# A change to a kernel

A Trainium2 kernel in raw Bass. Each change is traced through the code before it is run; then its result is given, and at the end why.

## The inputs

From the reference program:

~~~python
D_MODEL = 1024
BATCH = 1
SEQ = 512
DEPTH = 2
N_MIXERS = 2
N_META = 16
N_S5_LAYERS = (DEPTH + N_MIXERS - 1) // N_MIXERS
N_ATTN_LAYERS = DEPTH // N_MIXERS
S5_GROUP = 16
S5_GROUPS = D_MODEL // S5_GROUP
S5_STATE = 64
DT_MIN = 1e-3
DT_MAX = 1e-1
DA_HEADS = 8
DA_HEAD_DIM = D_MODEL // DA_HEADS // 2
DA_V_DIM = 2 * DA_HEAD_DIM
ROPE_THETA = 10000.0
Q_BLOCK = 128
D_FF = 256 * ((int(8 * D_MODEL / 3) + 255) // 256)
CONV_WIDTH = 3
EPS = 1e-6
kernel_name = "hybrid_s5_diffattn_convffn"
~~~

The reference program's inputs, by name, type and shape:

~~~text
x: float32 [1, 512, 1024]
meta_tokens: float32 [16, 1024]
norm_mix_gain: float32 [2, 1024]
norm_ffn_gain: float32 [2, 1024]
s5_a_re: float32 [1, 64, 64]
s5_a_im: float32 [1, 64, 64]
s5_log_dt: float32 [1, 64]
s5_b_re: float32 [1, 64, 64, 16]
s5_b_im: float32 [1, 64, 64, 16]
s5_c_re: float32 [1, 64, 16, 64]
s5_c_im: float32 [1, 64, 16, 64]
s5_d: float32 [1, 1024]
s5_w_glu: float32 [1, 1024, 2048]
s5_b_glu: float32 [1, 2048]
attn_w_qkv: float32 [1, 1024, 3072]
attn_lambda: float32 [1, 4, 64]
attn_subln_gain: float32 [1, 128]
attn_w_o: float32 [1, 1024, 1024]
ffn_w_up: float32 [2, 1024, 5632]
ffn_conv_w: float32 [2, 3, 5632]
ffn_conv_b: float32 [2, 5632]
ffn_w_down: float32 [2, 2816, 1024]
final_norm_gain: float32 [1024]
~~~

## The kernel

This version passes the check below. Parts that the changes do not touch are left out, as marked.

~~~python
import math
from contextlib import ExitStack
import numpy as np
import concourse.bass as bass
from concourse import mybir
F32 = mybir.dt.float32
F32R = mybir.dt.float32r
ACT = mybir.ActivationFunctionType
ALU = mybir.AluOpType
AX = mybir.AxisListType
P = 128
D = 1024
CT = D // P
META = 16
SEQ = 512
L = META + SEQ
FF = 2816
FT = FF // P
EPS = 1e-6
G, NST, GC = 64, 64, 16
T = 8
NK = L // T
# ... lines 23 to 47 left out
SCALE = HD ** -0.5
# ... lines 49 to 56 left out
MID = NK // 2
# ... lines 58 to 75 left out
        self.eng, self.sem, self.base, self.k = eng, sem, 0, 0
# ... lines 77 to 86 left out
def build(nc, inp, out):
# ... lines 88 to 90 left out
    with ctx:
        def sem(name):
            return ctx.enter_context(nc.semaphore(name))
# ... lines 94 to 105 left out
        actH = at("actH", [P, FT, L], F32R)
        O_ACTL = top[0]
        actL = at("actL", [P, FT, L], F32R)
# ... lines 109 to 114 left out
        PV = at("PV", [P, PV_COLS], F32)
# ... lines 116 to 158 left out
        ident, swap64, swap32, mask = (cst[:, i * P:(i + 1) * P] for i in range(4))
        sgn, nsgn = cst[:, 512:513], cst[:, 513:514]
        ps = ctx.enter_context(nc.psum_tensor("ps", [P, 8, 512], F32))
# ... lines 162 to 202 left out
        def split_hi(act, n, slot, half, nk=8):
# ... lines 204 to 206 left out
            nc.scalar.activation(wH[:, slot, 0:nk], raw[:, slot % 2, 0:nk], ACT.Copy).then_inc(w_hi, 1)
        def split_lo(pool, n, slot, nk=8):
            pool.wait_ge(w_hi, n + 1)
            nc.gpsimd.tensor_tensor(wL[:, slot, 0:nk], raw[:, slot % 2, 0:nk], wH[:, slot, 0:nk].bitcast(F32),
                                    ALU.subtract).then_inc(w_lo, 1)
# ... lines 212 to 225 left out
        def s5(name, shape, region, dt=F32):
            words = -(-int(np.prod(shape[1:])) // 8) * 8
            o = regions[region][0]
            regions[region][0] += words
            assert regions[region][0] <= regions[region][1], (name, words, regions)
            return nc.alloc_sbuf_tensor_at(name, list(shape), dt, offset=WORDS0 + 4 * o)
# ... lines 232 to 235 left out
        X2 = at("X2", [NK, T, D], F32, offset=o_x2)
        TT = s5("TT", [P, 2, T, BG, GC], 0)
        Z2 = s5("Z2", [NK, T, P], 0)
        WBT = s5("WBT", [P, BG, P], 0)
        rt1 = s5("rt1", [P, BG, NK], 0)
        rt2 = s5("rt2", [P, BG, NK], 0)
        Sst = s5("Sst", [P, BG, NK], 0)
        U = s5("U", [P, 2, BG, NK], 0)
        F1b = s5("F1b", [P, BG, T, GC], 0)
        regions[0][0] = max(regions[0][0], o_x2 + 8192)
        o_bn = regions[1][0]
        Bn = at("Bn", [G, 2, D], F32, offset=o_bn)
        Cn = at("Cn", [P, CT, 2, NST], F32, offset=o_bn + 2048)
        Dg = at("Dg", [G, GC, G], F32, offset=o_bn + 3072)
        E = s5("E", [P, 2, BG, T + 1, GC], 1)
        tmpE = s5("tmpE", [P, BG * (T + 1) * GC], 1)
        T1 = s5("T1", [P, 2, BQ, MID + 40], 1)
        T2 = s5("T2", [P, 2, BQ, MID + 40], 1)
        assert regions[1][0] - o_bn >= 4096
        FP1 = s5("FP1", [P, T + 1, NP], 1)
        FP2 = s5("FP2", [P, T + 1, NP], 1)
        F1a = s5("F1a", [P, BG, T, GC], 3)
        F2a = s5("F2a", [P, BG, T, GC], 2)
        F2b = s5("F2b", [P, BG, T, GC], 3)
        F1, F2 = (F1a, F1b), (F2a, F2b)
        Bst = s5("Bst", [P, G, GC], 2)
        Bsw = s5("Bsw", [P, G, GC], 2)
        Q1 = s5("Q1", [P, G, GC], 2)
        Q2 = s5("Q2", [P, G, GC], 2)
        xb = s5("xb", [NK, 2, T, P], 4)
        xg = s5("xg", [NK, BG, T, GC], 2)
        KD = s5("KD", [GC, BG * 15 * GC], 6)
        Kp = KD[:, :].rearrange("p (t g c) -> p t g c", g=BG, c=GC)
        R = s5("R", [P, 2, BG, NK], 5)
        P1 = s5("P1", [P, T + 1, NP], 6)
        P2 = s5("P2", [P, T + 1, NP], 1)
        TAB = s5("TAB", [P, 2, NP, 13], 2)
        TA, TB = TAB[:, :, :, 0:8], TAB[:, :, :, 8:13]
        TA1, TA2, TB1, TB2 = TA[:, 0], TA[:, 1], TB[:, 0], TB[:, 1]
        an = s5("an", [G, 2, 2, NST], 1)
        gain = s5("gain", [G, GC], 0)
        gd8 = s5("gd8", [CT, 2, P], 6)
# ... lines 278 to 283 stand in the diff
        pw = at("pw", [P, 4, NP], F32, offset=O_ACTH + D)
        dtb = at("dtb", [P, G], F32, offset=O_ACTH + D + 8 * G)
        sm = at("sm", [P, 32, NP], F32, offset=O_ACTH + D + 16 * G)
        tmpP = at("tmpP", [P, 1024], F32, offset=O_ACTL)
        tmpQ = at("tmpQ", [P, 1152], F32, offset=O_ACTL + 1024)
        eps_col = tiny[:, 0:1]
        nlam = tiny[:, 1:2]
        lam_s = tiny[:, 2:4]
        lam_e = tiny[:, 4:6]
        mn, esum = tiny[:, 8:10], tiny[:, 12:14]
        ratio = tiny[:, 14:15]
        inv = tiny[:, 16:26].rearrange("p (i c) -> p i c", c=2)
        hsq, hrt, hinv = (tiny[:, 32:37], tiny[:, 58:63]), tiny[:, 40:45], tiny[:, 48:53]
        sub_gain = tiny[:, 56:57]
        ysum = tiny[:, 64:72].rearrange("p (t c) -> p t c", c=2)
        ytot, yrt, yinv = tiny[:, 96:100], tiny[:, 100:104], tiny[:, 104:108]
        lam = tiny[:, 128:384]
        s_const = sem("s_const")
        s_x2 = [sem(f"s_x2{i}") for i in range(4)]
        s_an = sem("s_an")
        s_bn = sem("s_bn")
        s_cn = sem("s_cn")
        s_vec = sem("s_vec")
        s_dt = sem("s_dt")
        ones_set = sem("ones_set")
        pro_ps = sem("pro_ps")
        pro_act = sem("pro_act")
        dve_seq = sem("dve_seq")
        pool_seq = sem("pool_seq")
        act_seq = sem("act_seq")
        xb_in = [sem(f"xb_in{i}") for i in range(2)]
        an_read = sem("an_read")
        f_ready = sem("f_ready")
        dg_set = sem("dg_set")
        s_gd = sem("s_gd")
        g8_in = sem("g8_in")
        g8_ps = sem("g8_ps")
        mask16_set = sem("mask16_set")
        f1_set = sem("f1_set")
        xg_set = sem("xg_set")
        dd_set = sem("dd_set")
        f7_set = sem("f7_set")
        t_set = sem("t_set")
        t_mirrored = sem("t_mirrored")
        r_set = sem("r_set")
        s_half = sem("s_half")
        xt_ps = sem("xt_ps")
        xt_out = sem("xt_out")
        u_ps = sem("u_ps")
        u_set = sem("u_set")
        f_set = sem("f_set")
        ft_ps = sem("ft_ps")
        wbt_set = sem("wbt_set")
        e_set = sem("e_set")
        k_ps = sem("k_ps")
        k_copied = sem("k_copied")
        tt_in = [sem(f"tt_in{i}") for i in range(2)]
        v_ps = sem("v_ps")
        v_read = sem("v_read")
        z_scanned = sem("z_scanned")
        s_set = sem("s_set")
        y_ps = sem("y_ps")
        gelu_set = sem("gelu_set")
# ... lines 347 to 352 stand in the diff
        h_new = [sem(f"h_new{i}") for i in range(4)]
        hg_hi = [sem(f"hg_hi{i}") for i in range(3)]
        hg_lo = [sem(f"hg_lo{i}") for i in range(3)]
        sq_sum = [sem(f"sq_sum{i}") for i in range(3)]
        stat_ps = [sem(f"stat_ps{i}") for i in range(3)]
        stat_sqrt = [sem(f"stat_sqrt{i}") for i in range(3)]
        up_free = [sem(f"up_free{i}") for i in range(2)]
        conv_gate = [sem(f"conv_gate{i}") for i in range(2)]
        silu_set = [sem(f"silu_set{i}") for i in range(2)]
        act_set = [sem(f"act_set{i}") for i in range(2)]
        act_hi = [sem(f"act_hi{i}") for i in range(2)]
        act_lo = [sem(f"act_lo{i}") for i in range(2)]
        pro_act_dt = sem("pro_act_dt")
        pro_dve_a = sem("pro_dve_a")
        pv_set = sem("pv_set")
        x_sqrt = sem("x_sqrt")
        xr_set = sem("xr_set")
        kp_zero = sem("kp_zero")
        ta_set = sem("ta_set")
        tb_squared = sem("tb_squared")
        powers = sem("powers")
        q_set = sem("q_set")
        cs_in = sem("cs_in")
        lam_in = sem("lam_in")
        fgain_in = sem("fgain_in")
        lam_sum = sem("lam_sum")
        lam_exp = sem("lam_exp")
        rope_sw = sem("rope_sw")
        rope_ps = sem("rope_ps")
        qk_set = sem("qk_set")
        v_norm = sem("v_norm")
        v_turned = sem("v_turned")
        v_set = sem("v_set")
        v_zero = sem("v_zero")
        mask_set = sem("mask_set")
        head_in = sem("head_in")
        mask0_in = sem("mask0_in")
        sc_ps = sem("sc_ps")
        row_ps = sem("row_ps")
# ... lines 392 to 448 left out
        def _(sp):
# ... lines 450 to 454 left out
            def load_xb(b):
# ... lines 456 to 461 left out
                sp.dma_start(xb[2:NK, par], inp["x"][0][:, b * P:(b + 1) * P]
                             .rearrange("(k j) d -> k j d", j=T)).then_inc(xb_in[par], 16)
            def load_x2(q):
                j = slice(2 * q, 2 * q + 2)
                sp.dma_start(X2[0:2, j], inp["meta_tokens"].rearrange("(k j) d -> k j d", j=T)[:, j]).then_inc(s_x2[q], 16)
                sp.dma_start(X2[2:NK, j], inp["x"][0].rearrange("(k j) d -> k j d", j=T)[:, j]).then_inc(s_x2[q], 16)
# ... lines 468 to 517 left out
        def _(pe):
# ... lines 519 to 522 left out
            for i in range(2):
                mm = nc.tensor.transpose(ps[:, 1, i * G:(i + 1) * G], an[:, i].rearrange("g a n -> g (a n)"), ident[0:G, 0:G])
# ... lines 525 to 532 left out
            for t in range(CT):
                mm = nc.tensor.transpose(ps[:, 4 + t // 4, (t % 4) * P:(t % 4 + 1) * P],
                                         Cn[:, t].rearrange("p a n -> p (a n)"), ident)
# ... lines 536 to 538 left out
            for i in range(2):
                mm = nc.tensor.transpose(ps[:, 1, 256 + i * CT:256 + (i + 1) * CT], gd8[:, i], ident[0:CT, 0:CT])
            mm.then_inc(g8_ps, 1)
            def x_transposes(b):
# ... lines 543 to 546 left out
                for j in range(T):
                    mm = nc.tensor.transpose(ps[:, x_bank(b) + j // 4, (j % 4) * NK:(j % 4 + 1) * NK],
                                             xb[:, b % 2, j], ident[0:NK, 0:NK])
                mm.then_inc(xt_ps, 1)
            def u_transposes(b):
# ... lines 552 to 556 left out
                for g in range(BG):
                    mm = nc.tensor.transpose(ps[:, u_bank(b) + g // 4, (g % 4) * NK:(g % 4 + 1) * NK],
                                             xg[:, g].rearrange("k j c -> k (j c)"), ident[0:NK, 0:NK])
                mm.then_inc(u_ps, 1)
            def input_weights(b):
# ... lines 562 to 568 left out
                for g in range(BG):
                    o = ps[:, f_bank(b) + g // 4, (g % 4) * P:(g % 4 + 1) * P]
                    nc.tensor.matmul(o, F1[b % 2][:, g].rearrange("p j c -> p (j c)"), ident, is_transpose=True,
                                     start=True, stop=False)
                    mm = nc.tensor.matmul(o, F2[b % 2][:, g].rearrange("p j c -> p (j c)"), ident, start=False, stop=True)
# ... lines 574 to 576 left out
            def kernel_products(b):
# ... lines 578 to 590 left out
                for e in range(2):
                    for q in range(BQ):
                        mm = nc.tensor.matmul(k_at(q, e)[:, 0:GC], ident[:, (2 * q + e) * GC:(2 * q + e + 1) * GC],
                                              dd[:, b], start=False, stop=True)
                mm.then_inc(k_ps, 1)
            def inject(b):
                pe.wait_ge(wbt_set, b + 1)
                pe.wait_ge(u_set, b + 1)
                for r in range(2):
                    for q in range(BQ):
                        for e in range(2):
                            mm = nc.tensor.matmul(
                                ps[64 * e:64 * e + 64, 2 + r, q * NK:(q + 1) * NK],
                                WBT[:, 2 * q + r, 64 * e:64 * e + 64], U[:, b % 2, 2 * q + e],
                                start=True, stop=True)
                mm.then_inc(v_ps, 1)
            def y_at(q, e):
                return ps[0:NK, 6 + e, q * P:(q + 1) * P]
            def state_outputs(b):
                pe.wait_ge(s_set, b + 1)
                if b + 1 < CT:
                    pe.wait_ge(wbt_set, b + 2)
                else:
                    pe.wait_ge(gelu_set, b)
                for q in range(BQ):
                    for r in range(2):
                        for e in range(2):
                            half = slice(64 * e, 64 * e + 64)
                            nc.tensor.matmul(y_at(q, e), Sst[half, r * BQ + q], E[half, b % 2, 2 * q + r, 1:T + 1],
                                             start=q == 0 and r == 0, stop=False)
            def direct_outputs(b):
                pe.wait_ge(tt_in[b % 2], (b // 2 + 1) * T * 16)
                for q in range(BQ):
                    for e in range(2):
                        mm = nc.tensor.matmul(y_at(q, e), U[:, b % 2, 2 * q + e], TT[:, b % 2, :, 2 * q + e],
                                              start=False, stop=q == BQ - 1)
                mm.then_inc(y_ps, 1)
            def z_transposes(b):
                pe.wait_ge(gelu_set, b + 1)
                if b:
                    pe.wait_ge(z_lo, b)
                else:
                    pe.wait_ge(pv_set, 1)
                for j in range(T):
# ... lines 635 to 640 stand in the diff
                    pe.wait_ge(w_hi, n + 1)
                    pe.wait_ge(w_lo, n + 1)
                    if n == 0:
                        pe.wait_ge(k_copied, CT)
                    elif n == 1:
                        pe.wait_ge(s_half, CT)
                    elif n < 4:
                        pe.wait_ge(z_lo, CT)
                    else:
                        pe.wait_ge(glu_free, n // 2 + FREE)
                for k in range(k0, k1):
                    if n == 0:
                        pe.wait_ge(z_lo, k + 1)
                    for w, x, s0, s1 in ((wH, actH, True, False), (wH, actL, False, False), (wL, actH, False, True)):
                        for b, (t0, tw) in enumerate(ALL):
                            mm = nc.tensor.matmul(ps[:, bank + b, 0:tw], w[:, n % 4, k, :], x[:, k, t0:t0 + tw],
                                                  start=k == 0 and s0, stop=k == 7 and s1)
                if k1 == 8:
                    mm.then_inc(w_used, 1)
            x_transposes(0)
            input_weights(0)
            pe.wait_ge(s_vec, 16 * 8)
            for t, rows in enumerate((P, P, 96, 49)):
                mm = nc.tensor.transpose(ps[:, 0, t * P:t * P + rows], vstage[0:rows, t], ident[0:rows, 0:rows])
            mm.then_inc(pro_ps, 1)
            u_transposes(0)
            kernel_products(0)
            for b in range(CT):
                inject(b)
                if b == CT - 1:
                    glu_part(0, 0, CT - 3)
                if b:
# ... lines 673 to 681 stand in the diff
                if b + 1 < CT:
                    kernel_products(b + 1)
            def stat_products(i):
                pe.wait_ge(sq_sum[i], CT)
                for b in range(2):
                    mm = nc.tensor.matmul(ps[:, STAT[i] + b, 0:264], ones[:, :], acc[:, 264 * b:264 * b + 264],
                                          start=True, stop=True)
                mm.then_inc(stat_ps[i], 1)
            def hg_ready(i):
                def ready(kt):
                    pe.wait_ge(hg_hi[i], kt + 1)
                    pe.wait_ge(hg_lo[i], kt + 1)
                return ready
            def glu():
# ... lines 696 to 701 stand in the diff
                for n in range(2, 16):
                    glu_part(n, 0, CT)
            def ffn(l, spans, spans_down):
                nu, nd = (U_UP0, U_DN0) if l == 0 else (U_UP1, U_DN1)
                def pair(p, q, first=False):
                    if not first:
                        pe.wait_ge(up_free[l], p + FREE)
                    for c in range(2):
                        if first and q and c:
                            pe.wait_ge(stat_sqrt[2 * l], 1)
                        unit_products(pe, p * 2 + (nu + c), 2 * q + c, 4 * (1 - q) + 2 * c, hgH, hgL, spans,
                                      0, 8, True, True, hg_ready(2 * l) if p0(p) and c == 0 else None)
                p0 = lambda p: isinstance(p, int) and p == 0
                if l == 0:
                    pe.wait_ge(glu_free, CT + FREE)
                pair(0, 0, first=True)
                stat_products(2 * l)
                pair(1, 1, first=True)
                with pe.Fori(0, FT // 2 - 1) as i:
                    for q in range(2):
                        pair(i * 2 + (2 + q), q)
                if l == 1:
                    down_by_token()
                    return
                pe.wait_ge(up_free[l], FT + FREE)
                with pe.Fori(0, 2) as i:
                    for m in range(4):
                        pe.wait_ge(h_new[1], (i * 4 + (m - 1) if m else i * 3) + FREE)
                        for kc in range(3):
                            def ready(kt):
                                pe.wait_ge(act_hi[l], kt + 1)
                                pe.wait_ge(act_lo[l], kt + 1)
                            nk = (8, 8, 6)[kc]
                            unit_products(pe, i * 12 + (nd + 3 * m + kc), (3 * m + kc) % 4, 4 + 2 * (m % 2), actH, actL,
                                          spans_down, 8 * kc, nk, kc == 0, kc == 2, ready if m == 0 else None)
            def down_by_token():
                def residual(t):
                    for ct in range(CT):
                        nc.tensor.matmul(ps[:, 2 * t + ct // 4, (ct % 4) * P:(ct % 4 + 1) * P],
                                         hT[:, ct, META + t * P:META + (t + 1) * P], ident,
                                         is_transpose=True, start=ct % 4 == 0, stop=False)
                def products(kt, t, halves, last=False):
                    n = U_DN1 + kt
                    tok = slice(META + t * P, META + (t + 1) * P)
                    for x, ws in ((actH, (wH, wL)), (actL, (wH,))):
                        for w in ws:
                            for c in halves:
                                mm = nc.tensor.matmul(ps[:, 2 * t + c, :], x[:, kt, tok],
                                                      w[:, n % 4, 4 * c:4 * c + 4], start=False,
                                                      stop=last and w is ws[-1] and x is actL)
# ... lines 752 to 797 left out
            def v_transposes(h):
                pe.wait_ge(v_norm, h + 1 + FREE)
                bank = unit_bank(3 * h + 2)
                for t, (t0, tn) in enumerate(TILES):
                    o = ps[0:tn, bank + 1, 0:P] if t == 0 else ps[:, bank, (t - 1) * P:t * P]
                    mm = nc.tensor.transpose(o, vt[:, t0:t0 + tn], ident)
                if h == HEADS - 1:
                    mm = nc.tensor.transpose(ps[:, bank + 1, P:2 * P], v0T[:, :].rearrange("p h q -> p (h q)"), ident)
# ... lines 806 to 844 left out
            def turn_head(h):
# ... lines 846 to 849 left out
                for t in range(NQ):
                    mm = nc.tensor.transpose(turned(h)[:, t * P:(t + 1) * P], On[:, t], ident)
                if h == HEADS - 2:
                    mm = nc.tensor.transpose(ps[:, 1, 0:P], On[:, NQ], ident)
                mm.then_inc(ot_ps, 1)
            def attend(n):
# ... lines 856 to 863 left out
                for t in range(n_tiles(i)):
                    k0 = TILES[t][0]
                    mm = nc.tensor.transpose(probs_at(i)[:, t * P:(t + 1) * P], Ab[:, k0:k0 + P], ident)
# ... lines 867 to 974 left out
        def _(act):
# ... lines 976 to 988 left out
            nc.scalar.activation(rho[:, :], sm[:, 9], ACT.Exp, scale=8.0)
# ... lines 990 to 993 left out
            def gather(b):
# ... lines 995 to 999 left out
                for j in range(T):
                    ins = nc.scalar.activation(xg[:, :, T - 1 - j], xb[:, b % 2, j].rearrange("k (g c) -> k g c", g=BG),
                                               ACT.Copy, scale=ssq[:, 0, j:j + 1])
                ins.then_inc(xg_set, 1)
            def u_out(b):
                act.wait_ge(u_ps, b + 1)
                if b >= 2:
                    act.wait_ge(y_ps, b - 1)
                for h in range(2):
                    ins = nc.scalar.activation(U[:, b % 2, 4 * h:4 * h + 4],
                                               ps[:, u_bank(b) + h, 0:4 * NK].rearrange("p (g k) -> p g k", g=4), ACT.Copy)
                ins.then_inc(u_set, 1)
            def squares(q):
                act.wait_ge(s_x2[q], 32)
                for j in range(2 * q, 2 * q + 2):
                    if j:
                        act.wait_ge(act_seq, j)
                    nc.scalar.activation(junk[0:NK], X2[:, j], ACT.Square,
                                         accum_out=ssq[:, 0, j:j + 1]).then_inc(act_seq, 1)
            def turn_out(b):
                act.wait_ge(xt_ps, b + 1)
                for h in range(2):
                    o = hT[:, b].rearrange("p (k j) -> p j k", j=T)[:, 4 * h:4 * h + 4]
                    ins = nc.scalar.activation(o, ps[:, x_bank(b) + h, 0:4 * NK].rearrange("p (j k) -> p j k", j=4), ACT.Copy)
                ins.then_inc(xt_out, 1)
            def unscaled_weights(b):
                if b >= 2:
                    act.wait_ge(ft_ps, b - 1)
                nc.scalar.activation(F1[b % 2][:, :, 0], Bst[:, b * BG:(b + 1) * BG], ACT.Copy).then_inc(f7_set, 1)
            def halves(o, r, rows, scale=1.0):
                for e in range(2):
                    ins = nc.scalar.activation(
                        o[64 * e:64 * e + 64].rearrange("p (q r) c -> p q r c", r=2)[:, :, r],
                        rows[:, :, e], ACT.Copy, scale=scale)
# ... lines 1034 to 1041 left out
            nc.scalar.activation(pairs(Bsw)[:, :, 0], pairs(Bst)[:, :, 1], ACT.Copy, scale=-1.0)
            nc.scalar.activation(pairs(Bsw)[:, :, 1], pairs(Bst)[:, :, 0], ACT.Copy).then_inc(pro_act, 1)
            unscaled_weights(0)
            squares(1)
            act.wait_ge(q_set, 1)
            nc.scalar.activation(pairs(Q2)[:, :, 0], pairs(Q1)[:, :, 1], ACT.Copy)
            nc.scalar.activation(pairs(Q2)[:, :, 1], pairs(Q1)[:, :, 0], ACT.Copy, scale=-1.0).then_inc(pro_act, 1)
            squares(2)
            squares(3)
            act.wait_ge(act_seq, T)
            nc.scalar.activation(ssq[:, 2], ssq[:, 0], ACT.Sqrt, bias=eps_col[0:NK], scale=1.0 / D).then_inc(x_sqrt, 1)
            def weights_out(b):
                act.wait_ge(ft_ps, b + 1)
                if b:
                    act.wait_ge(v_ps, b)
                for h in range(2):
                    ins = nc.scalar.activation(WBT[:, 4 * h:4 * h + 4], ps[:, f_bank(b) + h, :], ACT.Copy)
                ins.then_inc(wbt_set, 1)
            def kernel_out(b):
                act.wait_ge(k_ps, b + 1)
                act.wait_ge(tt_in[(b - 1) % 2], ((b - 1) // 2 + 1) * T * 16)
                for q in range(BQ):
                    ins = nc.scalar.activation(
                        Kp[:, T - 1:2 * T - 1, 2 * q:2 * q + 2].rearrange("p t g c -> p g t c"),
                        ps[32 * q:32 * q + GC, 4:6, 384:512].rearrange("p e (t c) -> p e t c", c=GC), ACT.Copy)
                ins.then_inc(k_copied, 1)
            def decay(b):
                if b >= 2:
                    act.wait_ge(z_scanned, b - 1)
                elif b == 0:
                    act.wait_ge(kp_zero, 1)
                nc.scalar.activation(R[:, b % 2, :, 1:NK].rearrange("p (r q) k -> p r q k", r=2),
                                     rho[:, b * BQ:(b + 1) * BQ].unsqueeze(1).unsqueeze(3)
                                     .broadcast_to([P, 2, BQ, NK - 1]), ACT.Copy).then_inc(r_set, 1)
            def mirror(b):
                act.wait_ge(t_set, b + 1)
                nc.scalar.activation(T1[:, b % 2, :, 0:MID], T1[:, b % 2, :, 2 * MID:MID:-1], ACT.Copy)
                nc.scalar.activation(T2[:, b % 2, :, 0:MID], T2[:, b % 2, :, 2 * MID:MID:-1], ACT.Copy,
                                     scale=-1.0).then_inc(t_mirrored, 1)
# ... lines 1081 to 1087 stand in the diff
                        o, ps[0:NK, 6 + h, :].rearrange("k (q j c) -> k q j c", q=BQ, j=T), ACT.Gelu_apprx_tanh)
                ins.then_inc(gelu_set, 1)
            def z_round(b):
                act.wait_ge(zt_ps, b + 1)
                for h in range(2):
# ... lines 1093 to 1106 stand in the diff
            for b in range(CT):
                if b:
# ... lines 1109 to 1114 stand in the diff
                        gather(b + 2)
                        unscaled_weights(b + 2)
                    decay(b + 1)
# ... lines 1118 to 1130 stand in the diff
                                     scale=PV[:, ds(gain, 1)]).then_inc(hg_hi[i], 1)
            def glu():
                split_hi(act, 3, 3, 1)
                with act.Fori(0, 4) as i:
                    for q in range(2):
                        n = i * 4 + 2 * q
                        for c in range(2):
                            split_hi(act, n + (4 + c), 2 * q + c, i * 2 + (2 + q))
                        act.wait_ge(w_used, n + 2)
                        gate = ps[:, (2, 6)[q]:(2, 6)[q] + 2, 0:264]
                        nc.scalar.activation(span(cg, ALL), gate, ACT.Sigmoid,
                                             bias=PV[:, ds(i * 2 + (B_GLU + 8 + q), 1)]).then_inc(glu_sig, 1)
                        round_hg(0, i * 2 + q, i * 2 + (GAIN_FFN + q), (0, i * 2 + (q + 1)))
            def root(i):
                act.wait_ge(stat_ps[i], 1)
                nc.scalar.activation(span(sqt, ALL), ps[:, STAT[i]:STAT[i] + 2, 0:264], ACT.Sqrt, bias=eps_col,
                                     scale=1.0 / D).then_inc(stat_sqrt[i], 1)
            def ffn(l, spans, t0):
                nu, nd = (U_UP0, U_DN0) if l == 0 else (U_UP1, U_DN1)
                root(2 * l)
                with act.Fori(0, FT // 2) as i:
                    for q in range(2):
                        for c in range(2):
                            split_hi(act, i * 4 + (nu + 4 + 2 * q + c), 2 * q + c, i * 2 + (nu // 2 + 2 + q))
                        act.wait_ge(conv_gate[l], i * 2 + (q + 1))
                        nc.scalar.activation(cg[:, t0:], cg[:, t0:], ACT.Silu).then_inc(silu_set[l], 1)
                        act.wait_ge(act_set[l], i * 2 + (q + 1))
                        nc.scalar.activation(actH[:, ds(i * 2 + q, 1), t0:], cg[:, t0:].unsqueeze(1),
                                             ACT.Copy).then_inc(act_hi[l], 1)
                if l == 0:
                    with act.Fori(0, 2) as i:
                        for m in range(4):
                            for c in range(3 * m, 3 * m + 3):
                                split_hi(act, i * 12 + (nd + 4 + c), c % 4, i * 6 + (nd // 2 + 2 + c // 2),
                                         (8, 8, 6)[(c + 4) % 3] if c < 8 else 8)
                            round_hg(1, i * 4 + m, i * 4 + (GAIN_MIX + 8 + m), (1, i * 4 + (m + 1)))
                else:
                    for c in range(FT - 4):
                        split_hi(act, nd + 4 + c, c % 4, (nd + 4 + c) // 2)
                    for t in range(SEQ // P):
# ... lines 1171 to 1177 left out
                        nc.scalar.activation(yrt[:, t:t + 1], ytot[:, t:t + 1], ACT.Sqrt, bias=eps_col,
                                             scale=1.0 / D).then_inc(y_root, 1)
                        act.wait_ge(y_inv, t + 1)
                        act.wait_ge(y_gain, t + 1)
                        nc.scalar.activation(ytok[:, t, 0:D // 2], ytok[:, t, 0:D // 2], ACT.Copy,
                                             scale=yinv[:, t:t + 1]).then_inc(y_out[0], 1)
            def rope_swap(n):
# ... lines 1185 to 1189 left out
                for q in range(4):
                    p = 32 * (q ^ 1)
                    ins = nc.scalar.activation(span(turned_half[32 * q:32 * q + 32], ALL),
                                               ps[p:p + 32, unit_bank(n):unit_bank(n) + 2, 0:264], ACT.Copy,
                                               scale=1.0 if n % 3 else -SCALE)
# ... lines 1195 to 1197 left out
            def v_out(h):
# ... lines 1199 to 1203 left out
                nc.scalar.activation(vtok[:, 1:NT, o], ps[:, b].rearrange("p (t c) -> p t c", c=P), ACT.Copy)
                ins = nc.scalar.activation(vtok[0:META, 0:1, o], ps[0:META, b + 1:b + 2, 0:P], ACT.Copy)
                if h == HEADS - 1:
                    ins = nc.scalar.activation(V0[:, :], ps[:, b + 1, P:2 * P], ACT.Copy)
                ins.then_inc(v_set, 1)
            def exponentials(n):
# ... lines 1210 to 1212 left out
                for c in range(2):
                    ins = nc.scalar.activation(Pb[:, c, 0:nk], score_row(i, c), ACT.Exp, bias=mn[:, c:c + 1],
                                               scale=-1.0, accum_out=esum[:, c:c + 1])
                ins.then_inc(probs_set, 1)
            def attend(n):
                h, i = place_of(n)
                more = h + 1 < HEADS
                if n == 2 * NQ:
                    act.wait_ge(mask0_in, 16)
                    nc.scalar.activation(mask0B[:, :], mask0[:, :], ACT.Copy).then_inc(mask_set, 1)
# ... lines 1223 to 1245 left out
            def head_root(h):
                act.wait_ge(o_sq, step_of(h, NQ - 1) + 1 + (h == HEADS - 2))
                nt = NQ + (h == HEADS - 2)
                nc.scalar.activation(hrt[:, 0:nt], hsq[h % 2][:, 0:nt], ACT.Sqrt, bias=eps_col,
                                     scale=1.0 / P).then_inc(sub_root, 1)
            def head_out(h):
                act.wait_ge(ot_ps, h + 1 + FREE)
                ins = nc.scalar.activation(oH[:, h, META:L], turned(h), ACT.Copy, scale=sub_gain)
                if h == HEADS - 2:
                    ins = nc.scalar.activation(oH[:, :, 0:META], first_row, ACT.Copy, scale=sub_gain)
                ins.then_inc(o_hi, 1)
            def qkv_attention():
                root(1)
                act.wait_ge(w_used, U_QKV)
                nc.scalar.activation(identB[:, :], ident, ACT.Copy)
                nc.scalar.activation(maskB[:, :], mask, ACT.Copy).then_inc(mask_set, 1)
# ... lines 1262 to 1288 left out
        def _(dve):
            V = nc.vector
            link = Chain(dve, dve_seq)
            def cmul(e, lk, o, a, b, t):
# ... lines 1293 to 1296 left out
                e.tensor_tensor(o[0], t[0], t[1], ALU.subtract)
# ... lines 1298 to 1316 left out
            V.tensor_tensor(Dg[:, :], ident[0:G, 0:G].unsqueeze(1).broadcast_to([G, GC, G]),
# ... lines 1318 to 1320 left out
            link(V.tensor_scalar(sm[:, 13], sm[:, 12], MAGIC, None, ALU.subtract))
# ... lines 1322 to 1327 left out
            V.tensor_reduce(mask16[:, :], ident.rearrange("p (g c) -> p c g", c=GC), AX.X, ALU.add).then_inc(mask16_set, 1)
# ... lines 1329 to 1339 left out
            V.tensor_scalar(sm[:, 20], are, 1.0, None, ALU.subtract).then_inc(powers, 1)
# ... lines 1341 to 1348 left out
            link(V.tensor_tensor(sm[:, 28], sm[:, 24], sm[:, 25], ALU.subtract))
# ... lines 1350 to 1358 left out
            V.tensor_tensor(FP1[:, :], FP1[:, :], fs[0], ALU.subtract)
# ... lines 1360 to 1380 left out
            def output_product(b):
                if b >= 2:
                    dve.wait_ge(y_ps, b - 1)
# ... lines 1384 to 1412 left out
            def high(x, b):
                return x[:, b * BQ:(b + 1) * BQ].unsqueeze(3).broadcast_to([P, BQ, 5, 8])
            def rotation_products(b):
                o1, o2, t1, t2 = table(b)
                V.tensor_tensor(o1, low(TA1, b), high(TB1, b), ALU.mult)
                V.tensor_tensor(t1, low(TA2, b), high(TB2, b), ALU.mult)
                link(V.tensor_tensor(o2, low(TA2, b), high(TB1, b), ALU.mult))
            def rotation_sums(b):
                o1, o2, t1, t2 = table(b)
                V.tensor_tensor(t2, low(TA1, b), high(TB2, b), ALU.mult)
                link(V.tensor_tensor(o1, o1, t1, ALU.subtract))
                V.tensor_tensor(o2, o2, t2, ALU.add).then_inc(t_set, 1)
                dve.wait_ge(t_set, b + 1)
            def parts(t, k0=0, k1=NK):
                return t[:, :, k0:k1].rearrange("p (r q) k -> p r q k", r=2)
            def in_bank():
                return ps[:, 2:4, 0:4 * NK].rearrange("p r (q k) -> p r q k", q=BQ)
            def turns(t, b, k0, k1):
                return t[:, b % 2, :, k0:k1].unsqueeze(1).broadcast_to([P, 2, BQ, k1 - k0])
            def scan(b):
                dve.wait_ge(v_ps, b + 1)
                dve.wait_ge(t_mirrored, b + 1)
                dve.wait_ge(r_set, b + 1)
                v = ps[:, 2:4, 0:4 * NK]
                cells = in_bank()
                V.tensor_tensor(parts(rt1), turns(T1, b, 1, NK + 1), cells, ALU.mult).then_inc(v_read, 1)
                V.tensor_tensor(cells, turns(T2, b, 1, NK + 1), cells, ALU.mult).then_inc(v_read, 1)
                dve.wait_ge(v_read, 2 * b + 2)
                V.tensor_tensor(cells[:, 1], parts(rt1)[:, 0], cells[:, 1], ALU.add)
                link(V.tensor_tensor(cells[:, 0], parts(rt1)[:, 1], cells[:, 0], ALU.subtract))
                decays = R[:, b % 2].rearrange("p (r q) k -> p r (q k)", r=2)
                for r in range(2):
                    ins = V.tensor_tensor_scan(v[:, r], decays[:, r], v[:, r], 0.0, ALU.mult, ALU.add)
                ins.then_inc(z_scanned, 1)
                dve.wait_ge(z_scanned, b + 1)
            def states(b):
                w = NK - 1
                z = in_bank()[:, :, :, 0:w]
                V.tensor_tensor(parts(rt1, 0, w), turns(T1, b, 1, NK), z, ALU.mult)
                V.tensor_tensor(parts(rt2, 0, w), turns(T2, b, 1, NK), z, ALU.mult).then_inc(s_half, 1)
                dve.wait_ge(s_half, b + 1)
                if b:
                    dve.wait_ge(y_ps, b)
                s, x, y = parts(Sst, 1, NK), parts(rt1, 0, w), parts(rt2, 0, w)
# ... lines 1457 to 1472 stand in the diff
                                    ps[32 * q:32 * q + GC, 4:6, 384:512].rearrange("p e (t c) -> p e t c", c=GC))
            ins.then_inc(k_copied, 1)
            input_power(V, F1b, P1, Bst, 1).then_inc(f1_set, 1)
            for b in range(CT):
                scan(b)
                states(b)
# ... lines 1479 to 1495 stand in the diff
                        p = i * 2 + q
                        dve.wait_ge(glu_sig, p + 1)
                        V.scalar_tensor_tensor(span(cv, ALL), ps[:, (4, 0)[q]:(4, 0)[q] + 2, 0:264],
                                               PV[:, ds(i * 2 + (B_GLU + q), 1)], span(cg, ALL),
                                               ALU.add, ALU.mult).then_inc(glu_free, 1)
                        dve.wait_ge(glu_free, p + 2 + FREE)
                        V.tensor_tensor(hT[:, ds(p, 1)], hT[:, ds(p, 1)], cv[:, :].unsqueeze(1),
                                        ALU.add).then_inc(h_new[0], 1)
                        split_gain(0, p, i * 2 + (GAIN_FFN + q), p + 1)
            def ffn(l, spans, spans_down, t0):
                nu, nd = (U_UP0, U_DN0) if l == 0 else (U_UP1, U_DN1)
                if l == 0:
                    V.memset(u[:, :, 0:2], 0.0)
                dve.wait_ge(stat_sqrt[2 * l], 1)
                V.reciprocal(rstd[:, :], sqt[:, :]).then_inc(up_free[l], 1)
                dve.wait_ge(up_free[l], 1 + FREE)
                uin = [span(u[:, c, 2:2 + L], spans) for c in range(2)]
                c = (cg, cv)
                col = lambda i, k: PV[:, ds(i * 2 + k, 1)]
                with dve.Fori(0, FT // 2) as i:
                    link.enter(i, 6)
                    for q in range(2):
                        dve.wait_ge(w_used, i * 4 + (nu + 2 * q + 2))
                        V.tensor_tensor(uin[0], pspan(2 * (1 - q), spans), span(rstd, spans), ALU.mult)
                        V.tensor_tensor(uin[1], pspan(2 * (1 - q) + 1, spans), span(rstd, spans),
                                        ALU.mult).then_inc(up_free[l], 1)
                        dve.wait_ge(up_free[l], i * 2 + (q + 2) + FREE)
                        for k in range(2):
                            ins = V.tensor_scalar(c[k][:, t0:], u[:, k, 2 + t0:2 + L],
                                                  col(i, CONV_W + (3 * l + 2) * 2 * FT + k * FT + q),
                                                  col(i, CONV_B + l * 2 * FT + k * FT + q), ALU.mult, ALU.add)
                        link(ins)
                        for j in (1, 0):
                            for k in range(2):
                                ins = V.scalar_tensor_tensor(c[k][:, t0:], u[:, k, t0 + j:L + j],
                                                             col(i, CONV_W + (3 * l + j) * 2 * FT + k * FT + q),
                                                             c[k][:, t0:], ALU.mult, ALU.add)
                                if j == 0 and k == 0:
# ... lines 1534 to 1538 left out
                        V.tensor_tensor(actL[:, ds(i * 2 + q, 1), t0:], cg[:, t0:].unsqueeze(1),
                                        actH[:, ds(i * 2 + q, 1), t0:].bitcast(F32), ALU.subtract).then_inc(act_lo[l], 1)
# ... lines 1541 to 1620 left out
            def head_rest(h):
                dve.wait_ge(o_hi, h + 1)
                ins = V.scalar_tensor_tensor(oL[:, h, META:L], turned(h), sub_gain, oH[:, h, META:L].bitcast(F32),
                                             ALU.mult, ALU.subtract)
                if h == HEADS - 2:
                    ins = V.scalar_tensor_tensor(oL[:, :, 0:META], first_row, sub_gain, oH[:, :, 0:META].bitcast(F32),
                                                 ALU.mult, ALU.subtract)
                ins.then_inc(o_lo, 1)
            def qkv_attention():
# ... lines 1630 to 1636 left out
                link(V.tensor_tensor(nlam, lam_e[:, 1:2], lam_e[:, 0:1], ALU.subtract))
                link(V.tensor_scalar(nlam, nlam, LAMBDA_INIT, None, ALU.subtract))
# ... lines 1639 to 1673 left out
        def _(pool):
            V = nc.gpsimd
            link = Chain(pool, pool_seq)
            def cmul(o, a, b, t):
# ... lines 1678 to 1681 left out
                V.tensor_tensor(o[0], t[0], t[1], ALU.subtract)
# ... lines 1683 to 1690 left out
            for o in (pw[:, 0:2], pw[:, 2:4], TA[:, :, :, 1], TA[:, :, :, 2], TA[:, :, :, 4],
# ... lines 1692 to 1695 left out
                V.tensor_tensor(o[:, 0], sq[:, 0], sq[:, 1], ALU.subtract)
# ... lines 1697 to 1805 left out
~~~

## The check

Each version is built for the chip and then run in the instruction-level simulator with its race detector on. The run must end, and the outputs must be finite and agree with the reference within bounds. A version can fail by a data race, a semaphore race, a deadlock, NaN or inf, wrong values, a read of memory that it has not written, or a refusal by the build. The simulator fills memory that was never written with NaN and refuses most reads of bytes that still belong to an earlier tile.

## Change 1, to the kernel above

~~~diff
--- before.py
+++ after.py
@@ -278,6 +278,7 @@
         dv = s5("dv", [P, 3, CT], 6)
         mask16 = s5("mask16", [P, GC], 6)
         dd = s5("dd", [P, CT, GC], 6)
+        minus_id = s5("minus_id", [P, P], 6, F32R)
         rho = s5("rho", [P, NP], 1)
         ssq = s5("ssq", [NK, 3, T], 0)
         junk = at("junk", [P, D], F32, offset=O_ACTH)
@@ -347,6 +348,8 @@
         zt_ps = sem("zt_ps")
         z_hi = sem("z_hi")
         z_lo = sem("z_lo")
+        zr_ps = sem("zr_ps")
+        minus_set = sem("minus_set")
         STAT = (2, 0, 2)
         glu_sig = sem("glu_sig")
         glu_free = sem("glu_free")
@@ -635,6 +638,17 @@
                     mm = nc.tensor.transpose(ps[:, j // 4, (j % 4) * NK:(j % 4 + 1) * NK],
                                              Z2[:, j], ident[0:NK, 0:NK])
                 mm.then_inc(zt_ps, 1)
+            def z_rests(b):
+                pe.wait_ge(z_hi, b + 1)
+                pe.wait_ge(minus_set, 1)
+                for j in range(T):
+                    o = ps[:, j // 4, (j % 4) * NK:(j % 4 + 1) * NK]
+                    nc.tensor.matmul(o, Z2[:, j], ident[0:NK, 0:NK], is_transpose=True, start=j % 4 == 0, stop=False)
+                for h in range(2):
+                    high = actH[:, b].rearrange("p (k j) -> p j k", j=T)[:, 4 * h:4 * h + 4]
+                    mm = nc.tensor.matmul(ps[:, h, 0:4 * NK].rearrange("p (j k) -> p j k", j=4), minus_id[:, :], high,
+                                          start=False, stop=True)
+                mm.then_inc(zr_ps, 1)
             def glu_part(n, k0, k1):
                 bank = (4, 2, 0, 6)[n % 4]
                 if k0 == 0:
@@ -673,9 +687,12 @@
                     z_transposes(b - 1)
                 if b + 1 < CT:
                     input_weights(b + 1)
+                    if b:
+                        z_rests(b - 1)
                     x_transposes(b + 1)
                     u_transposes(b + 1)
                 else:
+                    z_rests(b - 1)
                     glu_part(0, CT - 3, CT - 2)
                 state_outputs(b)
                 direct_outputs(b)
@@ -696,6 +713,7 @@
                 glu_part(1, 0, 2)
                 z_transposes(CT - 1)
                 glu_part(0, CT - 2, CT - 1)
+                z_rests(CT - 1)
                 glu_part(1, 2, CT - 1)
                 glu_part(0, CT - 1, CT)
                 glu_part(1, CT - 1, CT)
@@ -1081,7 +1099,7 @@
             def gelu(b):
                 act.wait_ge(y_ps, b + 1)
                 if b:
-                    act.wait_ge(zt_ps, b)
+                    act.wait_ge(zr_ps, b)
                 for h in range(2):
                     o = Z2[:, :, :].rearrange("k j (q e c) -> k e q j c", q=BQ, e=2)[:, h]
                     ins = nc.scalar.activation(
@@ -1093,14 +1111,22 @@
                     o = actH[:, b].rearrange("p (k j) -> p j k", j=T)[:, 4 * h:4 * h + 4]
                     ins = nc.scalar.activation(o, ps[:, h, 0:4 * NK].rearrange("p (j k) -> p j k", j=4), ACT.Copy)
                 ins.then_inc(z_hi, 1)
+            def z_low(b):
+                act.wait_ge(zr_ps, b + 1)
+                for h in range(2):
+                    o = actL[:, b].rearrange("p (k j) -> p j k", j=T)[:, 4 * h:4 * h + 4]
+                    ins = nc.scalar.activation(o, ps[:, h, 0:4 * NK].rearrange("p (j k) -> p j k", j=4), ACT.Copy)
+                ins.then_inc(z_lo, 1)
             gather(0)
             weights_out(0)
             u_out(0)
             mirror(0)
             unscaled_weights(1)
+            mirror(1)
             turn_out(0)
             decay(0)
             gather(1)
+            nc.scalar.activation(minus_id[:, :], ident, ACT.Copy, scale=-1.0).then_inc(minus_set, 1)
             act.wait_ge(pro_ps, 4)
             nc.scalar.activation(PV[:, 0:352], ps[:, 0, 0:352], ACT.Copy)
             nc.scalar.activation(PV[:, 352:401], ps[:, 0, 384:433], ACT.Copy).then_inc(pv_set, 1)
@@ -1109,6 +1135,8 @@
                     z_round(b - 1)
                 if b + 1 < CT:
                     weights_out(b + 1)
+                    if b:
+                        z_low(b - 1)
                     turn_out(b + 1)
                     u_out(b + 1)
                     if b + 2 < CT:
@@ -1118,13 +1146,16 @@
                 if b in (1, 2):
                     split_hi(act, b - 1, b - 1, 0)
                 if b == CT - 1:
+                    z_low(b - 1)
                     act.wait_ge(ft_ps, CT)
                     split_hi(act, 2, 2, 1)
                 gelu(b)
                 if b + 1 < CT:
                     kernel_out(b + 1)
-                    mirror(b + 1)
+                    if b + 2 < CT:
+                        mirror(b + 2)
             z_round(CT - 1)
+            z_low(CT - 1)
             def round_hg(i, ct, gain, new):
                 act.wait_ge(h_new[new[0]], new[1] + FREE)
                 nc.scalar.activation(hgH[:, ds(ct, 1)], hT[:, ds(ct, 1)], ACT.Copy,
@@ -1457,16 +1488,11 @@
                 V.tensor_tensor(s[:, 0], x[:, 1], y[:, 0], ALU.subtract)
                 V.tensor_tensor(s[:, 1], x[:, 0], y[:, 1], ALU.add).then_inc(s_set, 1)
                 dve.wait_ge(s_set, b + 1)
-            def z_rest(b):
-                dve.wait_ge(z_hi, b + 1)
-                for h in range(2):
-                    v = lambda t: t[:, b].rearrange("p (k j) -> p j k", j=T)[:, 4 * h:4 * h + 4]
-                    ins = V.tensor_tensor(v(actL), ps[:, h, 0:4 * NK].rearrange("p (j k) -> p j k", j=4),
-                                          v(actH).bitcast(F32), ALU.subtract)
-                ins.then_inc(z_lo, 1)
             dve.wait_ge(ta_set, 1)
             rotation_products(0)
             rotation_sums(0)
+            rotation_products(1)
+            rotation_sums(1)
             dve.wait_ge(k_ps, 1)
             for q in range(BQ):
                 ins = V.tensor_copy(Kp[:, T - 1:2 * T - 1, 2 * q:2 * q + 2].rearrange("p t g c -> p g t c"),
@@ -1479,17 +1505,16 @@
                 if b + 1 < CT:
                     output_product(b + 1)
                     output_powers(b + 1)
-                    rotation_products(b + 1)
-                    rotation_sums(b + 1)
-                if b:
-                    z_rest(b - 1)
-            z_rest(CT - 1)
+                    if b + 2 < CT:
+                        rotation_products(b + 2)
+                        rotation_sums(b + 2)
             def split_gain(i, ct, gain, n):
                 dve.wait_ge(hg_hi[i], n)
                 V.scalar_tensor_tensor(hgL[:, ds(ct, 1)], hT[:, ds(ct, 1)], PV[:, ds(gain, 1)],
                                        hgH[:, ds(ct, 1)].bitcast(F32), ALU.mult, ALU.subtract).then_inc(hg_lo[i], 1)
             def glu():
                 dve.wait_ge(pv_set, 1)
+                dve.wait_ge(y_ps, CT)
                 V.memset(acc[:, :], 0.0).then_inc(glu_free, 1)
                 with dve.Fori(0, 4) as i:
                     for q in range(2):
~~~

### Trace

1. The hunks in order.
- `minus_id`: [128,128] F32R, 128 words in region 6 after `dd`.
- Semaphores `zr_ps` and `minus_set` are new.
- PE gains `z_rests(b)`: eight transposes of `Z2` into banks 0 and 1, then two matmuls of `minus_id` by `actH[:, b]`.
- PE loop: `z_rests(b-1)` follows `input_weights(b+1)`, or follows `z_transposes` at b=7; `z_rests(7)` sits in `glu`.
- ACT `gelu(b)` waits `zr_ps` instead of `zt_ps`.
- ACT `z_low(b)`: banks 0,1 to `actL[:, b]`, increments `z_lo`. `mirror(1)` moves to the prologue, and `minus_id` is written there.
- ACT loop: `z_low(b-1)` added, `mirror(b+2)` replaces `mirror(b+1)`, `z_low(7)` added at the end.
- DVE: `z_rest` is removed with its `z_hi` waits, rotations run one block further ahead, and `glu` waits `y_ps` CT before `memset(acc)`.

2. Does the PSUM group give z minus high? The transposes use `start=j % 4 == 0`. For bank 0, j=0 clears the bits on all four quadrants; j=1,2,3 write columns 66-131, 132-197 and 198-263 with bits clear, so they overwrite. An fp32 transpose sets the bits, as the Trainium skill's PSUM page says (only its 1- and 2-byte output forms are the exception). The matmul then has `start=False` over the same 264 columns and adds. Its output view (j k) matches `high` in (j k), 4*66=264 columns, inside one bank. Bank 1 repeats this from j=4. `minus_id` is symmetric, so the stationary transposition is harmless. Products of -1 with the already rounded F32R `actH` need no further rounding, so the value matches the removed subtraction.

3. Operand legality. Both matmul operands are F32R in SBUF, 128 partitions each. The moving operand has an element step of 8 along k; dim 0 steps one row. ACT reads PSUM and writes SBUF in `z_low`, which is legal. `minus_id` is written by ACT from `ident` with scale -1, and PE waits `minus_set` 1. First read is `z_rests(0)` at b=1; no unwritten read. Nothing in the engine pages forbids the stepped moving operand.

4. Banks 0 and 1 between engines. `z_rests(b)` waits `z_hi` b+1, so `z_round(b)` has read both halves before the overwrite. `z_low(b)` waits `zr_ps` b+1. The next `z_transposes(b+1)` waits `z_lo` b+1. For n=2, `glu_part` waits `z_lo` CT before using banks 0,1. The removed DVE reader leaves only ACT there. `x_bank` and `u_bank` bodies and their waits are left out; if they use banks 0,1 under a `z_lo` wait, `z_low(b-1)` still precedes `turn_out(b+1)` on ACT and `z_rests(b-1)` precedes `x_transposes(b+1)` on PE, so no cycle forms.

5. Could `input_weights(b+1)` spoil banks 0,1 between transposes and rests? `z_rests` writes its sums afresh, but `z_round(b-1)` reads the first ones. `state_outputs` writes banks 6,7 and waits `wbt_set` b+2, which fits weights in 6,7; the `f_bank` line is left out. The overlap of `input_weights` with that read existed in the same order before.

6. `Z2` reuse. `gelu(b)` waits `zr_ps` b; the last PE reader of block b-1 is `z_rests(b-1)`. At b=1 it needs `zr_ps` 1. PE issues `z_rests(0)` before `direct_outputs(1)`, and ACT reaches `z_round(0)` before it. For b=7, `zr_ps` 7 comes from `z_rests(6)`. Closed by the changed wait.

7. Deadlock, first trips. b=0: no z work. b=1: PE `inject(1)`, `z_transposes(0)` (gelu_set 1, pv_set), `input_weights(2)`, `z_rests(0)` (z_hi 1). ACT: `z_round(0)`, `weights_out(2)` (ft_ps 3, from PE before `z_rests`), `z_low(0)` (zr_ps 1), `turn_out(2)`. Each wait points to something earlier. Middle, b=4: PE `z_transposes(3)` wants `z_lo` 3, given by `z_low(2)` in ACT trip 3.

8. Last trip, b=7. `glu_part(0,0,5)` wants `z_lo` up to 5, given by `z_low(4)` in trip 5. `z_transposes(6)` wants `z_lo` 6, from trip 6. ACT then does `z_round(6)`, splits, `z_low(6)`; PE does `z_rests(6)` after `z_hi` 7. `glu_part(0,5,6)` wants 6. In `glu`, `glu_part(0,6,7)` wants 7, from `z_low(6)`, which lies ahead of `gelu(7)`. `z_rests(7)` wants `z_hi` 8; `glu_part(0,7,8)` wants 8, from `z_low(7)`. `glu_part(1,2,7)` reads blocks 2..6, covered by the earlier wait for 7. No cycle.

9. Rotation tables. `T1` and `T2` hold two parities. The prologue fills 0 and 1; `rotation_sums(0)` ends in a `t_set` wait, so scratch from block 0 is finished before `rotation_products(1)`. At trip b, `rotation_products(b+2)` rewrites parity b%2 after `states(b)`, which waits `s_half` b+1 and `s_set` b+1, so its reads are complete. `mirror(b)` finished before `scan(b)` by `t_mirrored`. `mirror(b+2)` waits `t_set` b+3. At b=5 block 7 is made; b=6 makes none. Eight increments of each are kept, each semaphore from a single engine.

10. Does early block 1 hit `Dg`? Offsets from `o_bn`: E 2304, `tmpE` to 3456, T1 parity 0 to 3748, parity 1 to 4040; T2 parity 0 to 4332. `Dg` is 3072-4096, so it overlaps both T1 parities and 56 words of T2 parity 0. `rotation_products(0)` already wrote over it at the same prologue spot. The `Dg` reads are left out, so whether one completion covers all of `Dg` stays open, though B products must precede `Q1` and `Bst` use.

11. `actL` was scratch, `tmpP` of GpSimd at `O_ACTL` and `tmpQ` of the DVE at `O_ACTL + 1024`. `z_low(0)` writes it from ACT. The chain is `zr_ps` 1, `z_hi` 1, `zt_ps` 1, `gelu_set` 1, `y_ps` 1, `s_set` 1, after DVE's prologue. Scratch used by later DVE blocks there would already have destroyed `actL[:, 1:5]`, so the low blocks are free of it.

12. `acc`. The removed `z_rest(7)` waited `z_hi` 8 and so shielded `memset(acc)` from PE and ACT use of aliased S5 memory. The new wait `y_ps` CT covers reads of U, TT, Sst, E, and the KD copies through `tt_in`. It does not cover `Z2` or `minus_id`, read by `z_rests(7)`. The address of `acc` is left out. Later `cv` writes wait `glu_sig`, hence `w_used` 2, after `z_rests(7)`.

13. `minus_id` lifetime runs past `dd`, whose last read is `kernel_products(7)`. What overlays region 6 and its limit are left out; 128 words is a small growth and the assert cannot be evaluated.

14. Weighing. The arithmetic, bank hand-over, buffer parities and semaphore counts close. The open risks, in order, are a race through aliasing of `acc` or region 6 during `z_rests(7)`, then the region 6 assert. Neither is shown by a printed line. The riskiest new access is the PE overwrite of banks 0,1, closed by `pe.wait_ge(z_hi, b + 1)`. The forecast is a pass.

Verdict before the run: it passes the check (chance of passing: 69 in 100).

### Result

The version passed the check. It also gave the right result on a Trainium2 chip.

## Why change 1 passed

A near version failed with a data race:

~~~text
RaceCondition: Single-core race (core 0)
WRITE(acc_61) without proper synchronization with prior op READ(KD_116) that updates tt_in1 to 400, but this WRITE only waited on tt_in1 >= 384. The prior op is SDMA packets on HWDGE queue of SP (qSPDynamicHW) engines 0,1,2,3,4,5,6,7,8,9,10,11,12,13,14,15 (#101 on engine 0).
Prior Instruction I-261 :  SP DMACopy wait:S[k_copied]>=8 out=[dt.float32@TT_90_set+1024:[[2048, 16], [1, 1024]]] in=[dt.float32@KD_116_set:[[1920, 16], [1, 1024]]] queue=qSPDynamicHW mode=Copy oob_is_err=True cce_op=AluOpType.bypass single_packet=False ant_dge_precooked=False  update:S[tt_in1]+=16
[cut]
~~~

From that version to this one:

~~~diff
--- before.py
+++ after.py
@@ -1515,4 +1515,5 @@
             def glu():
                 dve.wait_ge(pv_set, 1)
+                dve.wait_ge(y_ps, CT)
                 V.memset(acc[:, :], 0.0).then_inc(glu_free, 1)
                 with dve.Fori(0, 4) as i:
~~~

The weak place is `V.memset(acc[:, :], 0.0)` in the DVE's `glu`. The near version's message shows that `acc` overlaps bytes of `KD`, which SP's DMAs copy into `TT`.

Before the change, `z_rest(CT - 1)` stood ahead of the memset. Its wait for `z_hi` 8 implied `zt_ps` 8, `gelu_set` 8 and `y_ps` 8. `direct_outputs(7)` reaches `y_ps` 8 only after `pe.wait_ge(tt_in[b % 2], (b // 2 + 1) * T * 16)`, which for b = 7 is 4 × 8 × 16 = 512.

With `z_rest` gone, the DVE's strongest such wait is `dve.wait_ge(y_ps, b)` in `states(7)`. `y_ps` 7 covers the odd blocks only up to block 5, so `tt_in1` is known to be 3 × 128 = 384. The message names exactly that: the memset "only waited on tt_in1 >= 384", while the first `KD` copy of block 7 raises it to 400.

The passing version adds `dve.wait_ge(y_ps, CT)`, which restores 512 and so the end of all eight copies. The deciding rule is in the Trainium skill's DMA page: only the full completion count says that a DMA is finished. The code supplies the chain and the message supplies the overlap.

The trace in hindsight. The forecast was right. Step 12 decided it: the removed `z_rest(7)` shielded the memset, and `y_ps` CT covers "the KD copies through `tt_in`". Recounted, that is 512 against the 384 left by `y_ps` 7. One detail of step 8 is false: in trip 7 ACT runs `z_round(6)`, then `z_low(6)`, and only then `split_hi(act, 2, 2, 1)`; no split stands between the first two. The absence of a cycle does not depend on it.

Step 14 called the bank overwrite the riskiest access, though step 12 had the place where the near version broke.

The pass settles, for the simulator, the open doubts of step 12 (`Z2` and `minus_id` against `acc`) and step 13 (region 6 fits). It also settles steps 4, 5, 10 and 11, which rested on left-out lines: `x_bank`, `f_bank`, the readers of `Dg`, and the scratch in `actL`. The right result on the chip was measured separately.

To carry over. When work moves off an engine, list the waits that go with it and trace what each implied for that engine's next write to aliased memory. Recount the DMA semaphore value that the remaining waits still guarantee.
